# A change to a kernel

A Trainium2 kernel in raw Bass. Each change is traced through the code before it is run; then its result is given, and at the end why.

## The inputs

From the reference program:

~~~python
D_MODEL = 1024
BATCH = 1
SEQ = 1024
DEPTH = 1
N_META = 16
D_INNER = 2 * D_MODEL
D_ATTN = D_INNER // 4
D_CONV = D_INNER // 4
D_SSM = D_INNER // 2
ATTN_HEADS = 4
ATTN_QK_DIM = D_ATTN // (2 * ATTN_HEADS)
ATTN_V_DIM = 2 * ATTN_QK_DIM
SCONV_WIDTH = 3
SSM_HEAD_DIM = 64
SSM_HEADS = D_SSM // SSM_HEAD_DIM
SSM_GROUPS = 4
SSM_STATE = 128
SSM_CONV_WIDTH = 4
SSM_CONV_DIM = D_SSM + 2 * SSM_GROUPS * SSM_STATE
CHUNK = 128
N_PAD = CHUNK - N_META
NORM_EPS = 1e-5
MASK_VALUE = -1e30
IN_SPLIT_SIZES = (D_ATTN, D_ATTN, D_ATTN, D_ATTN,
                  D_CONV, D_CONV, D_CONV, D_CONV,
                  D_SSM, SSM_CONV_DIM, SSM_HEADS)
N_IN = sum(IN_SPLIT_SIZES)
IN_SPLIT_POINTS = tuple(int(s) for s in np.cumsum(IN_SPLIT_SIZES)[:-1])
kernel_name = "hybrid_diffattn_shortconv_ssd_meta"
_drawn_inputs = setup_inputs
def setup_inputs(seed: int = 0) -> dict:
    key = jax.random.key(seed)
    ks = jax.random.split(key, 16)
    nrm = jax.random.normal
    dt0 = jnp.exp(jax.random.uniform(ks[11], (DEPTH, SSM_HEADS), minval=math.log(1e-3), maxval=math.log(1e-1)))
    return {
        "x": nrm(ks[0], (BATCH, SEQ, D_MODEL), jnp.float32),
        "meta_tokens": nrm(ks[1], (N_META, D_MODEL), jnp.float32),
        "norm_w": 1.0 + 0.02 * nrm(ks[2], (DEPTH, D_MODEL), jnp.float32),
        "w_in": nrm(ks[3], (DEPTH, D_MODEL, N_IN), jnp.float32) * D_MODEL ** -0.5,
        "w_out": nrm(ks[4], (DEPTH, D_INNER, D_MODEL), jnp.float32) * D_INNER ** -0.5,
        "attn_lambda": 0.1 * nrm(ks[5], (DEPTH, 4, ATTN_QK_DIM), jnp.float32),
        "attn_norm_w": 1.0 + 0.02 * nrm(ks[6], (DEPTH, ATTN_V_DIM), jnp.float32),
        "sconv_w": nrm(ks[7], (DEPTH, SCONV_WIDTH, D_CONV), jnp.float32) * SCONV_WIDTH ** -0.5,
        "ssm_conv_w": nrm(ks[8], (DEPTH, SSM_CONV_WIDTH, SSM_CONV_DIM), jnp.float32) * SSM_CONV_WIDTH ** -0.5,
        "ssm_conv_b": 0.02 * nrm(ks[9], (DEPTH, SSM_CONV_DIM), jnp.float32),
        "ssm_a_log": jnp.log(jax.random.uniform(ks[10], (DEPTH, SSM_HEADS), minval=1.0, maxval=16.0)),
        "ssm_dt_bias": dt0 + jnp.log(-jnp.expm1(-dt0)),
        "ssm_d": 1.0 + 0.02 * nrm(ks[12], (DEPTH, SSM_HEADS), jnp.float32),
        "ssm_norm_w": 1.0 + 0.02 * nrm(ks[13], (DEPTH, D_SSM), jnp.float32),
        "final_norm_w": 1.0 + 0.02 * nrm(ks[14], (D_MODEL,), jnp.float32),
    }
def setup_inputs(seed=0):
    import zlib
    import numpy as np
    out = dict(_drawn_inputs(seed))
    spreads = {}
    factors = {'norm_w': 2.699,
     'attn_lambda': 23.9,
     'attn_norm_w': 64.0,
     'ssm_conv_b': 29.152,
     'ssm_d': 64.0,
     'ssm_norm_w': 39.976,
     'final_norm_w': 8.251}
    for name, (base, spread) in spreads.items():
        noise = np.random.default_rng([zlib.crc32(name.encode()), seed]).standard_normal(out[name].shape)
        drawn = base * np.exp(spread * noise) if base else spread * noise
        out[name] = __import__('jax').numpy.asarray(drawn.astype(out[name].dtype))
    for name, factor in factors.items():
        out[name] = (out[name] * factor).astype(out[name].dtype)
    return out
~~~

## The kernel

This version passes the check below. Parts that the changes do not touch are left out, as marked.

~~~python
import math
from contextlib import ExitStack
import numpy as np
import concourse.bass as bass
from concourse import mybir
F32 = mybir.dt.float32
F32R = mybir.dt.float32r
BF16 = mybir.dt.bfloat16
ALU = mybir.AluOpType
ACT = mybir.ActivationFunctionType
AX = mybir.AxisListType
P = 128
D = 1024
T = 1024
META = 16
L = META + T
PIECES = 3
PW = 348
LP = PIECES * PW
KD = D // P
N_IN = 7184
HEADS = 4
QK = 64
QB = T // P
CH = QB + 1
SH = 16
R = SH // HEADS
HD = 64
GW = R * HD
XB = 4
OB = 4
XT = D // P
KO = 2 * D // P
HALF = D // 2
EPS = 1e-5
LAM_INIT = 0.8 - 0.6 * math.exp(-0.3 * 0)
MASK = -1e30
O_TOP = 2.0 ** 64
C_Q, C_K, C_V, C_G, C_CB, C_CC, C_CH, C_GC = (512 * n for n in range(8))
C_Z, C_XS, C_B, C_C, C_DT = 4096, 5120, 6144, 6656, 7168
TILES = [(C_Q, P), (C_K, P), (C_V, P), (C_G, P), (C_XS, GW), (C_XS + P, GW), (C_B, P), (C_C, P),
         (C_Z, GW), (C_Z + P, GW), (C_CB, P), (C_CC, P), (C_CH, P), (C_GC, P)]
NT = len(TILES)
(TQ, TK, TV, TG, TXS0, TXS1, TB, TC, TZ0, TZ1, TCB, TCC, TCH, TGC) = range(NT)
PZ = TZ0 * PIECES
PPI = (NT - 2) * PIECES + QB
def first_piece(t):
    return t * PIECES if t <= TZ0 else PZ + QB + (t - TCB) * PIECES
def tile_of(p):
    return divmod(p, PIECES) if p < PZ else (TCB + (p - PZ - QB) // PIECES, (p - PZ - QB) % PIECES)
R_CW, R_CB, R_SW, R_SN, R_NW, R_AN, R_END = 0, 64, 80, 92, 100, 108, 109
def half_pieces(tiles, d):
    units = [[] for _ in range(len(tiles) * PIECES * 2)]
    tail = [[] for _ in range(6)]
    places = units + tail
    n = 0
    for t in tiles:
        units[n] += [("load", t + 2, d), ("split", t + 1, d)]
        if t == TXS0:
            units[n].append(("params", 0, d))
        for tc in range(PIECES):
            p = first_piece(t) + tc
            units[n].append(("project", (p, 0), d))
            units[n + 1] += [("project", (p, 1), d), ("piece", p, d)]
            n += 2
        if TXS0 <= t <= TC:
            for tap in range(4):
                places[n - 1 + tap].append(("taps", (t, tap), d))
            places[n + 3].append(("gate_taps", t, d))
        if t == TGC:
            for part in range(5):
                places[n - 1 + part].append(("conv", part, d))
    return units, tail
def ahead():
    out = [("load", 0, 1)]
    units = half_pieces([TQ, TK, TV], 1)[0]
    beside = {4: "dt", 7: "dt_cum", 9: "dt_stat", 11: "dt_row"}
    def pieces(n):
        for _ in range(n):
            at = len(done)
            if at in beside:
                out.append((beside[at], 0, 1))
            out.extend(units[at])
            done.append(at)
    done = []
    for r in range(-3, CH):
        if r == 0:
            out.append(("parameters", 0, 1))
        for name, lead in (("x_square", 3), ("x_mean", 2), ("x_power", 2), ("x_scale", 1), ("x_turn", 1), ("x_load", 1 + XB),
                           ("x_prod", 0), ("x_high", 0), ("x_low", 0)):
            if 0 <= r + lead < CH and not (name == "x_load" and r + lead < XB):
                out.append((name, r + lead, 1))
        if r == -1:
            out.append(("w_dt", 0, 1))
        if r == 1:
            out.append(("load", 1, 1))
            out.append(("lambda", 0, 1))
        if r == 2:
            out.append(("lambda_out", 0, 1))
        if r == 3:
            out.append(("split", 0, 1))
        if r == 5:
            out.append(("dt_piece", 0, 1))
            pieces(1)
        if r == 6:
            pieces(1)
        if r == 7:
            out.append(("dt_piece", 1, 1))
    out.append(("dt_piece", 2, 1))
    pieces(len(units) - len(done))
    return out
def schedule(last):
    out = []
    def add(name, arg=0, d=0):
        if not (last and d):
            out.append((name, arg, d))
    def ahead(name, t, d):
        add(name, t % NT, d + t // NT)
    def filler(units, slots):
        state = [0, 0.0]
        def fill(weight=1.0):
            state[1] += weight
            while state[0] < len(units) and state[0] < len(units) * state[1] / slots - 1e-9:
                emit(units[state[0]])
                state[0] += 1
        return fill
    def emit(unit):
        for name, arg, d in unit:
            if name in ("load", "split"):
                ahead(name, arg, d)
            else:
                add(name, arg, d)
# ... lines 133 to 219 left out
PAUSE = 4
ATT_FILL = (2, 2, 2, 2, 2, 2, 2, 2, 0)
SCAN_FILL = (1,) * 8 + (1.5, 1.5, 0)
LAST_FILL = (1,) * 9 + (0, 0)
BODY = schedule(False)
LAST = schedule(True)
AHEAD = ahead()
DVE_OWN = 82
class Chain:
    def __init__(self, sem, per):
        self.sem, self.per, self.base, self.n, self.before = sem, per, 0, 0, None
    def begin(self, i):
        if self.before is None:
            self.before = self.n
        self.base, self.n = self.before + i * self.per, 0
    def end(self):
        assert self.n == self.per, self.n
    def __call__(self, eng, ins):
        self.n += 1
        ins.then_inc(self.sem, 1)
        eng.wait_ge(self.sem, self.base + self.n)
def tiles_of(tc):
    return -(-(min((tc + 1) * PW, L) - META) // P) + 1
def token_cols(c):
    return (0, META) if c == 0 else (META + P * (c - 1), META + P * c)
def build(nc, x, meta_tokens, norm_w, w_in, w_out, attn_lambda, attn_norm_w, sconv_w, ssm_conv_w,
# ... lines 246 to 250 left out
    with ExitStack() as ctx:
        def sb(name, shape, dt=F32):
            return ctx.enter_context(nc.sbuf_tensor(name, shape, dt))
        def sem(name):
            return ctx.enter_context(nc.semaphore(name))
        u_hi = sb("u_hi", [P, KD, LP], F32R)
        u_lo = sb("u_lo", [P, KD, LP], F32R)
        w_raw = sb("w_raw", [P, 2, KD, P])
        w_hi = sb("w_hi", [P, 2, KD, P], F32R)
        w_lo = sb("w_lo", [P, 2, KD, P], F32R)
        work = sb("work", [P, 12528])
        taken = [0]
        def part(n):
            taken[0] += n
            return work[:, taken[0] - n:taken[0]]
        q_map = [part(LP), part(LP)]
        k_t = part(LP)
        v_t = part(LP)
        gate = part(LP)
        prob_flat = part(2 * L)
# ... lines 271 to 281 left out
        assert OB * T <= 4 * LP and OB * T + QB * D <= taken[0] <= 12528
        y_hi = u_hi[:, :, :].rearrange("p k n -> p (k n)")[:, 0:OB * T].rearrange("p (b n) -> p b n", b=OB)
        y_lo = u_lo[:, :, :].rearrange("p k n -> p (k n)")[:, 0:OB * T].rearrange("p (b n) -> p b n", b=OB)
        wo_raw = w_raw[:, :, :, :].rearrange("p b k n -> p (b k n)").rearrange("p (b n) -> p b n", b=OB)
        wo_hi = w_hi[:, :, :, :].rearrange("p b k n -> p (b k n)").rearrange("p (b n) -> p b n", b=OB)
# ... lines 287 to 321 left out
        rows = conv_g[:, 0:P]
        w_dt = conv_g[:, P:P + KD * SH].rearrange("p (k n) -> p k n", k=KD)
        par = sb("par", [P, R_END])
        par_cw = sb("par_cw", [P, 4, 4])
# ... lines 326 to 333 left out
        n_lam = sb("n_lam", [P, 1])
        wd_hi = sb("wd_hi", [P, KD, SH], F32R)
        wd_lo = sb("wd_lo", [P, KD, SH], F32R)
        dt_bias = conv_g[0:SH, 3 * P:3 * P + 1]
        a_bc = sb("a_bc", [P, SH])
# ... lines 339 to 344 left out
        def few(n):
            used[0] += n
            assert used[0] <= 128
            return small[:, used[0] - n:used[0]]
# ... lines 349 to 367 left out
        ps = ctx.enter_context(nc.psum_tensor("ps", [P, 8, 512], F32))
        pb = [ps[:, 0, :], ps[:, 1, :]]
        s_ps = ps[:, 2:5, :].rearrange("p b n -> p (b n)")
        t_ps = [ps[:, 5, :], ps[:, 6, :]]
        o_ps = ps[:, 7, :]
        x_ps = [ps[:, 2, :], ps[:, 3, :]]
        y_ps = [ps[:, 4, :], ps[:, 5, :]]
        st_ps = ps[:, 6, :]
        yt_ps = ps[:, 7, :]
        dt_ps = [ps[:, 4, :], ps[:, 7, :], ps[:, 4, :]]
        u_ps = [ps[:, 2:4, :].rearrange("p b n -> p (b n)"), ps[:, 5:7, :].rearrange("p b n -> p (b n)")]
        params_in = sem("params_in")
        x_in = [sem(f"x_in{b}") for b in range(XB)]
        consts = sem("consts")
        x_sq = sem("x_sq")
        x_ms = sem("x_ms")
        x_rs = sem("x_rs")
        x_n = sem("x_n")
        x_tr = sem("x_tr")
        u_prod = sem("u_prod")
        u_hi_ok = sem("u_hi_ok")
        u_lo_ok = sem("u_lo_ok")
        par_tr = sem("par_tr")
        par_ok = sem("par_ok")
        lam_sum = sem("lam_sum")
        lam_exp = sem("lam_exp")
        lam_row = sem("lam_row")
        lam_pe = sem("lam_pe")
        lam_ok = sem("lam_ok")
        dt_pe = sem("dt_pe")
        wd_hi_ok = sem("wd_hi_ok")
        wd_lo_ok = sem("wd_lo_ok")
        rows_in = sem("rows_in")
        dt_row_ok = sem("dt_row_ok")
        dt_tr = sem("dt_tr")
        dt_x = sem("dt_x")
        dt_e = sem("dt_e")
        adt_ok = sem("adt_ok")
        cum_pe = sem("cum_pe")
        acum_ok = sem("acum_ok")
        acum_tr = sem("acum_tr")
        acum_row = sem("acum_row")
        acum_st = sem("acum_st")
        stat_x = sem("stat_x")
# ... lines 412 to 460 left out
        y_gated = sem("y_gated")
# ... lines 462 to 491 left out
        def _(eng):
            def load_x(r):
                if r >= XB:
                    eng.wait_ge(x_tr, r - XB + 1)
                n = META if r == 0 else P
                src = meta_tokens if r == 0 else x_rows[(r - 1) * P:r * P, :]
                eng.dma_start(x_buf[r % XB][0:n, 0:D], src).then_inc(x_in[r % XB], 16)
            for guard in primed:
                eng.sem_inc(guard, 1)
# ... lines 501 to 520 left out
            def load_out(half, k, b):
                eng.dma_start(y_raw[:, b, :], y_dram[bass.ds(k * P, P), :]).then_inc(yw_in[b], 16)
                eng.dma_start(wo_raw[:, b, :], w_out_rows[bass.ds(k * P, P), half * HALF:(half + 1) * HALF]).then_inc(yw_in[b], 16)
            def iteration(i, steps):
                for step, a, d in steps:
                    it = i + d
                    if step == "load":
                        at, by = TILES[a]
                        eng.wait_ge(w_lo_ok, it * NT + a + 1)
                        eng.dma_start(w_raw[:, a % 2, :, :], w_in_t[:, :, bass.ds(it * by + at, P)]).then_inc(w_in_ok[a % 2], 16)
                    elif step == "x_load":
                        load_x(a)
                    elif step == "dt_row":
                        eng.wait_ge(acum_row, 1)
                        eng.dma_start(acum_dram, dt_rows).then_inc(acum_st, 16)
                    elif step == "store_attn":
                        eng.wait_ge(attn_ok, it * QB + QB + 1)
                        eng.dma_start(y_dram[bass.ds(it * P, P), :], gate[:, META:L]).then_inc(attn_st, 16)
                    elif step == "conv" and a == 4:
                        eng.wait_ge(convg_ok, it + 2)
                        eng.dma_start(y_dram[bass.ds(it * P + HEADS * P, P), :], conv_y[:, :]).then_inc(convg_st, 16)
                    elif step == "decay":
                        eng.wait_ge(seg_ok, it * QB + max(a - 2, 0) + 1)
                        eng.dma_start(acum_b[:, a % 2, :, :],
                                      acum_dram[bass.ds(it * R, R), a * P:(a + 1) * P].partition_broadcast(P)).then_inc(acum_in[a % 2], 16)
                    elif step == "store_ssm":
                        eng.wait_ge(ys_ok, it * QB + QB + 1)
                        for t in range(2):
                            eng.dma_start(y_dram[bass.ds(it * GW + (2 * HEADS + t) * P, P), :], ys[:, t, :]).then_inc(ssm_st, 16)
                    elif step == "out_load":
                        eng.wait_ge(attn_st, 16 * HEADS + 16)
                        eng.wait_ge(s_done, HEADS * 2 * QB + 1)
                        eng.wait_ge(v_tr, HEADS + 1)
                        eng.wait_ge(w_lo_ok, HEADS * NT + 2)
                        load_out(0, a, a)
# ... lines 556 to 560 left out
            def load_group(half, g):
                for b in range(OB):
                    n = half * KO + OB * g + b
                    eng.wait_ge(y_lo_ok, n - OB + 2)
                    eng.wait_ge(wo_lo_ok, n - OB + 2)
                    load_out(half, OB * g + b, b)
# ... lines 567 to 583 left out
        def _(eng):
# ... lines 585 to 598 left out
            eng.memset(m_half[:, :], -0.5).then_inc(consts, 1)
            eng.memset(u_hi[:, :, L:LP].bitcast(F32), 0.0).then_inc(consts, 1)
            eng.memset(u_lo[:, :, L:LP].bitcast(F32), 0.0).then_inc(consts, 1)
            eng.wait_ge(consts, 8)
            def power(n, to, of, rows_=P):
                return eng.tensor_tensor(to[0:rows_, n:n + 1], of[0:rows_, n:n + 1], m_half[0:rows_, :], ALU.pow)
            def low_w(n, b):
                eng.wait_ge(yw_hi, n + 1)
                eng.tensor_tensor(wo_lo[:, b, :], wo_raw[:, b, :], wo_hi[:, b, :].bitcast(F32), ALU.subtract).then_inc(wo_lo_ok, 1)
            def iteration(i, steps):
                for step, a, d in steps:
                    it = i + d
                    if step == "split":
                        eng.wait_ge(w_hi_ok, it * NT + a + 1)
                        eng.tensor_tensor(w_lo[:, a % 2, :, :], w_raw[:, a % 2, :, :],
                                          w_hi[:, a % 2, :, :].bitcast(F32), ALU.subtract).then_inc(w_lo_ok, 1)
                    elif step == "x_power":
                        eng.wait_ge(x_ms, a + 1)
                        power(a % XB, rs, ms, META if a == 0 else P).then_inc(x_rs, 1)
                    elif step == "w_dt":
                        eng.wait_ge(wd_hi_ok, 1)
                        eng.tensor_tensor(wd_lo[:, :, :], w_dt, wd_hi[:, :, :].bitcast(F32), ALU.subtract).then_inc(wd_lo_ok, 1)
                    elif step == "x_low":
                        ca, cb = token_cols(a)
                        src = (k_t, v_t)[a % 2][:, 0:KD * (cb - ca)].rearrange("p (k n) -> p k n", k=KD)
                        eng.wait_ge(u_hi_ok, a + 1)
                        eng.tensor_tensor(u_lo[:, :, ca:cb], src, u_hi[:, :, ca:cb].bitcast(F32), ALU.subtract).then_inc(u_lo_ok, 1)
                    elif step == "o_norm":
                        eng.wait_ge(o_ms_ok, it * QB + a + 2)
                        power(0, o_rs, o_ms).then_inc(o_rs_ok, 1)
                    elif step == "chunk" and a < CH - 1:
                        n = META if a == 0 else P
                        eng.wait_ge(xdt_ok, it * CH + a + 1)
                        eng.wait_ge(scan_done, it * CH + max(a - 1, 0) + 1)
                        eng.tensor_tensor(xdd[0:n, a % 2, :].rearrange("p (r d) -> p r d", r=R),
                                          xdt[0:n, a % 2, :].rearrange("p (r d) -> p r d", r=R),
                                          sg[0:n, 2, a, :].unsqueeze(2).to_broadcast([n, R, HD]), ALU.mult).then_inc(xdd_ok, 1)
                    elif step == "carry":
                        eng.wait_ge(state_ok, it * (CH - 1) + a + 1)
                        eng.tensor_tensor(state_d[:, :].rearrange("p (r d) -> p r d", r=R),
                                          state[:, :].rearrange("p (r d) -> p r d", r=R),
                                          sg[:, 4, a, :].unsqueeze(2).to_broadcast([P, R, HD]), ALU.mult).then_inc(sd_ok, 1)
                    elif step == "norm":
                        eng.wait_ge(z_ms_ok, it * QB + a + 1)
                        power(a % 2, z_rs, z_ms).then_inc(z_rs_ok, 1)
                    elif step == "out_split":
                        low_w(a, a)
            iteration(-1, AHEAD)
# ... lines 647 to 656 left out
        def _(eng):
            def high(n, b):
                eng.wait_ge(yw_in[b], (n - b) * (32 // OB) + 32)
                eng.copy(y_hi[:, b, :], y_raw[:, b, :])
                eng.copy(wo_hi[:, b, :], wo_raw[:, b, :]).then_inc(yw_hi, 1)
            def iteration(i, steps):
                for step, a, d in steps:
# ... lines 664 to 680 left out
                    elif step == "w_dt":
                        eng.wait_ge(params_in, 80)
                        eng.copy(wd_hi[:, :, :], w_dt).then_inc(wd_hi_ok, 1)
                    elif step == "x_high":
                        ca, cb = token_cols(a)
                        src = (k_t, v_t)[a % 2][:, 0:KD * (cb - ca)].rearrange("p (k n) -> p k n", k=KD)
                        eng.wait_ge(u_prod, a + 1)
                        eng.copy(u_hi[:, :, ca:cb], src).then_inc(u_hi_ok, 1)
                    elif step == "lambda":
                        eng.wait_ge(lam_sum, 1)
                        eng.activation(lam_s[:, 2:4], lam_s[:, 0:2], ACT.Exp).then_inc(lam_exp, 1)
                        eng.wait_ge(params_in, 80)
                        eng.activation(a_bc[:, :], a_bc[:, :], ACT.Exp).then_inc(lam_exp, 1)
                    elif step == "dt":
                        eng.wait_ge(dt_x, 1)
                        eng.activation(sp[:, 1, :], sp[:, 0, :], ACT.Abs).then_inc(dt_e, 1)
                        eng.wait_ge(dt_e, 1)
                        eng.activation(sp[:, 2, :], sp[:, 1, :], ACT.Exp, scale=-1.0).then_inc(dt_e, 1)
                    elif step == "dt_stat":
                        eng.wait_ge(stat_x, 1)
                        for n in (2, 3, 4):
                            ins = eng.activation(stat[:, n, :, :], stat[:, n, :, :], ACT.Exp)
                        ins.then_inc(stat_e, 1)
                    elif step == "piece":
                        t, tc = tile_of(a)
                        cols = slice(tc * PW, (tc + 1) * PW)
                        src = pb[a % 2][:, 0:PW]
                        if t not in (TK, TCH):
                            eng.wait_ge(piece_done, it * PPI + a + 2)
                        if t == TQ:
                            eng.wait_ge(s_done, it * 2 * QB + 1)
                            eng.mul(q_map[0][0:QK, cols], src[0:QK, :], QK ** -0.5)
                            eng.mul(q_map[1][QK:P, cols], src[QK:P, :], QK ** -0.5).then_inc(bank_free[a % 2], 1)
                        elif t == TV:
                            eng.wait_ge(v_tr, it + 1)
                            eng.copy(v_t[:, cols], src).then_inc(bank_free[a % 2], 1)
                        elif t == TCB:
                            eng.wait_ge(convg_ok, it + 1)
                            eng.copy(conv_b_s[:, cols], src).then_inc(bank_free[a % 2], 1)
                        elif t == TCC:
                            eng.wait_ge(convg_ok, it + 1)
                            eng.copy(conv_u[:, 2 + tc * PW:2 + (tc + 1) * PW], src).then_inc(bank_free[a % 2], 1)
                        elif t in (TG, TGC):
                            eng.activation(th_piece[:, a % 2, :], src, ACT.Tanh, scale=0.5).then_inc(th_ok, 1)
                        elif TXS0 <= t <= TC:
                            eng.wait_ge(raw_free, it * 4 + t - TXS0 + 1)
                            if t == TXS1:
                                eng.wait_ge(scan_done, it * CH + 1)
                            eng.copy(raws[(t - TXS0) % 2][:, 3 + tc * PW:3 + (tc + 1) * PW], src).then_inc(bank_free[a % 2], 1)
                    elif step == "gate_taps":
                        n = a - TXS0
# ... lines 732 to 807 left out
            def finish(t):
                eng.wait_ge(f_rs_ok, t + 1)
                eng.wait_ge(hw_ok, t + 1)
                eng.activation(h_res[:, t, 0:HALF], h_res[:, t, 0:HALF], ACT.Copy, scale=f_rs[:, t:t + 1]).then_inc(f0_ok, 1)
# ... lines 812 to 820 left out
        def _(eng):
# ... lines 822 to 829 left out
            def low_y(n, b):
                eng.wait_ge(yw_hi, n + 1)
                eng.tensor_tensor(y_lo[:, b, :], y_raw[:, b, :], y_hi[:, b, :].bitcast(F32), ALU.subtract).then_inc(y_lo_ok, 1)
            def iteration(i, steps):
                for step, a, d in steps:
                    it = i + d
                    if step == "parameters":
                        eng.wait_ge(par_tr, 1)
                        own(eng, eng.tensor_copy(par[:, :], o_ps[:, 0:R_END]))
                    elif step == "x_mean":
                        n = META if a == 0 else P
                        at = a % XB
                        eng.wait_ge(x_sq, a + 1)
                        if a >= XB:
                            eng.wait_ge(x_rs, a - XB + 1)
                        eng.tensor_scalar(ms[0:n, at:at + 1], ss[0:n, at:at + 1], 1.0 / D, EPS, ALU.mult, ALU.add).then_inc(x_ms, 1)
                    elif step == "x_scale":
                        n = META if a == 0 else P
                        at = a % XB
                        eng.wait_ge(x_rs, a + 1)
                        eng.tensor_scalar(x_buf[at][0:n, 0:D], x_buf[at][0:n, 0:D], rs[0:n, at:at + 1], None, ALU.mult).then_inc(x_n, 1)
                    elif step == "x_prod":
                        ca, cb = token_cols(a)
                        n = cb - ca
                        dst = (k_t, v_t)[a % 2][:, 0:KD * n].rearrange("p (k n) -> p k n", k=KD)
                        eng.wait_ge(x_tr, a + 1)
                        if a >= 2:
                            eng.wait_ge(u_lo_ok, a - 1)
                        eng.tensor_tensor(dst, u_ps[a % 2].rearrange("p (k n) -> p k n", k=KD)[:, :, 0:n],
                                          par[:, R_NW:R_AN].unsqueeze(2).to_broadcast([P, KD, n]), ALU.mult).then_inc(u_prod, 1)
                    elif step == "lambda":
                        own(eng, eng.tensor_scalar(a_norm[:, :], par[:, R_AN:R_END], 0.5 * (1.0 - LAM_INIT), None, ALU.mult))
                        eng.wait_ge(params_in, 80)
                        own(eng, eng.tensor_scalar(d_bc[:, :], d_bc[:, :], 0.5, None, ALU.mult))
                        own(eng, eng.tensor_tensor(lam_p[:, :, :], lam_in[:, 0:4:2, :], lam_in[:, 1:4:2, :], ALU.mult))
                        eng.tensor_reduce(lam_s[:, 0:2], lam_p[:, :, :], AX.X, ALU.add).then_inc(lam_sum, 1)
                    elif step == "lambda_out":
                        eng.wait_ge(lam_exp, 1)
                        own(eng, eng.tensor_tensor(lam_s[:, 4:5], lam_s[:, 2:3], lam_s[:, 3:4], ALU.subtract))
                        eng.tensor_scalar(lam_s[:, 5:6], lam_s[:, 4:5], LAM_INIT, -1.0, ALU.add, ALU.mult).then_inc(lam_row, 1)
                        eng.wait_ge(lam_pe, 1)
                        eng.tensor_copy(n_lam[:, :], o_ps[:, 0:1]).then_inc(lam_ok, 1)
                        eng.wait_ge(lam_ok, 1)
                    elif step == "dt_piece":
                        eng.wait_ge(dt_pe, a + 1)
                        eng.wait_ge(params_in, 80)
                        src = dt_ps[a]
                        lo = META if a == 0 else 0
                        hi = min(L - a * PW, PW)
                        at = a * PW + P - META
                        if a == 0:
                            eng.tensor_scalar(dt_rows[:, 0:META], src[0:SH, 0:META], dt_bias, None, ALU.add)
                        eng.tensor_scalar(dt_rows[:, at + lo:at + hi], src[0:SH, lo:hi], dt_bias, None, ALU.add).then_inc(dt_row_ok, 1)
                    elif step == "dt":
                        eng.wait_ge(dt_tr, 1)
                        eng.tensor_copy(sp[:, 0, :], dt_ps[0][:, 0:CH * SH]).then_inc(dt_x, 1)
# ... lines 886 to 899 left out
                        eng.scalar_tensor_tensor(sp[:, 4, :].rearrange("p (c h) -> p c h", c=CH), sp[:, 5, :].rearrange("p (c h) -> p c h", c=CH), -1.0,
                                                 a_bc[:, :].unsqueeze(1).to_broadcast([P, CH, SH]), ALU.mult, ALU.mult).then_inc(adt_ok, 1)
                    elif step == "dt_stat":
                        eng.wait_ge(cum_pe, 1)
                        eng.tensor_copy(stat[:, 1, :, :], o_ps[:, 0:CH * SH]).then_inc(acum_ok, 1)
                        eng.wait_ge(acum_ok, 1)
                        own(eng, eng.tensor_copy(stat[:, 4, :, :], o_ps[:, CH * SH:2 * CH * SH]))
                        own(eng, eng.tensor_copy(stat[:, 3, :, :], stat[:, 1, :, :]))
                        eng.tensor_tensor(stat[:, 2, :, :], stat[:, 4, :, :], stat[:, 1, :, :], ALU.subtract).then_inc(stat_x, 1)
                    elif step == "dt_row":
                        eng.wait_ge(acum_tr, 1)
                        eng.tensor_copy(dt_rows[:, 0:4 * P], ps[0:SH, 5, :])
                        eng.tensor_copy(dt_rows[:, 4 * P:8 * P], ps[0:SH, 6, :])
                        eng.tensor_copy(dt_rows[:, 8 * P:9 * P], ps[0:SH, 7, 0:P]).then_inc(acum_row, 1)
                        eng.wait_ge(stat_e, 1)
                        own(eng, eng.tensor_scalar(stat[:, 2:4, :, :], stat[:, 2:4, :, :], 0.5, None, ALU.mult))
# ... lines 916 to 932 left out
                    elif step == "piece":
                        t, tc = tile_of(a)
                        cols = slice(tc * PW, (tc + 1) * PW)
                        src = pb[a % 2][:, 0:PW]
                        done = bank_free[a % 2]
                        if t == TK:
                            eng.wait_ge(piece_done, it * PPI + a + 2)
                            eng.wait_ge(s_done, it * 2 * QB + 1)
                            eng.tensor_copy(k_t[:, cols], src).then_inc(done, 1)
                        elif t == TG:
                            eng.wait_ge(attn_st, it * 16 + 16)
                            eng.wait_ge(th_ok, it * 6 + tc + 1)
                            eng.scalar_tensor_tensor(gate[:, cols], th_piece[:, a % 2, :], 1.0, src, ALU.add, ALU.mult).then_inc(done, 1)
                        elif t == TCH:
                            eng.wait_ge(piece_done, it * PPI + a + 2)
                            eng.wait_ge(bank_free[(a - PIECES) % 2], it * (PPI // 2) + (a - PIECES) // 2 + 2)
                            c2 = slice(2 + tc * PW, 2 + (tc + 1) * PW)
                            eng.tensor_tensor(conv_u[:, c2], src, conv_u[:, c2], ALU.mult).then_inc(done, 1)
                        elif t == TGC:
                            eng.wait_ge(th_ok, it * 6 + 3 + tc + 1)
                            eng.scalar_tensor_tensor(conv_g[:, cols], th_piece[:, a % 2, :], 1.0, src, ALU.add, ALU.mult).then_inc(done, 1)
                    elif step == "taps":
                        t, j = a
                        n = t - TXS0
                        dst = (xs[:, 0, :], xs[:, 1, :], b_t, c_t)[n]
                        src = raws[n % 2]
                        if j == 0:
                            for b in range(2):
                                eng.wait_ge(bank_free[b], it * (PPI // 2) + (PIECES * (t + 1) + 1 - b) // 2 + 1)
                            own(eng, eng.tensor_scalar(dst, src[:, 0:LP], par_cw[:, 0, n:n + 1], par_cb[:, n:n + 1], ALU.mult, ALU.add))
                        else:
                            ins = eng.scalar_tensor_tensor(dst, src[:, j:j + LP], par_cw[:, j, n:n + 1], dst, ALU.mult, ALU.add)
                            if j < 3:
                                own(eng, ins)
# ... lines 967 to 1008 left out
                    elif step == "attn_out":
                        eng.wait_ge(o_tr, it * QB + a + 1)
                        ca, cb = token_cols(a + 1)
                        eng.scalar_tensor_tensor(gate[:, ca:cb], o_ps[:, 2 * P:3 * P], a_norm[:, 0:1], gate[:, ca:cb],
                                                 ALU.mult, ALU.mult).then_inc(attn_ok, 1)
                    elif step == "conv":
# ... lines 1015 to 1024 left out
                    elif step == "decay":
                        eng.wait_ge(acum_in[a % 2], it * 64 + 16 * ((a + 1) // 2))
                        eng.wait_ge(scan_done, it * CH + max(a - 1, 0) + 1)
                        for r in range(R):
                            ins = eng.tensor_scalar(lmat[:, a % 2, r, :], acum_b[:, a % 2, r, :], sg[:, 1, a, r:r + 1], 0.0,
                                                    ALU.subtract, ALU.min)
                        ins.then_inc(seg_ok, 1)
                    elif step == "chunk":
# ... lines 1033 to 1089 left out
            def add_bank(half, t):
                eng.wait_ge(out_bank, half * QB + t + 1)
                h = h_res[:, t, half * HALF:(half + 1) * HALF]
                eng.tensor_tensor(h, ps[:, t, :], h, ALU.add).then_inc(h_ok, 1)
# ... lines 1094 to 1110 left out
            def finish(t):
                eng.wait_ge(f_rs_ok, t + 1)
                eng.scalar_tensor_tensor(h_res[:, t, HALF:D], h_res[:, t, HALF:D], f_rs[:, t:t + 1], w_fin[:, HALF:D], ALU.mult, ALU.mult).then_inc(f_ok, 1)
# ... lines 1114 to 1124 left out
        def _(eng):
            def turn(dst, src, n=P):
                return eng.transpose(dst, src, ident[0:n, 0:n])
            eng.wait_ge(consts, 8)
            def project(dst, m, cols, wh, wl, ks=range(KD)):
                terms = [(wh, u_hi), (wh, u_lo), (wl, u_hi)]
                for k in ks:
                    for n, (w, u) in enumerate(terms):
                        ins = eng.matmul(dst, w[:, k, 0:m], u[:, k, cols], start=(k == 0 and n == 0), stop=(k == KD - 1 and n == 2))
                return ins
            def multiply(n, b, t, first, last):
                terms = [(y_hi, wo_hi), (y_hi, wo_lo), (y_lo, wo_hi)]
                for m, (y, w) in enumerate(terms):
                    ins = eng.matmul(ps[:, t, :], y[:, b, t * P:(t + 1) * P], w[:, b, :], start=(first and m == 0),
                                     stop=(last and m == 2), skip_group_check=True)
                return ins
            def out_tile(n, b, half, first, banks=range(QB)):
                eng.wait_ge(y_lo_ok, n + 2)
                eng.wait_ge(wo_lo_ok, n + 2)
                for t in banks:
                    if first and half == 1:
                        eng.wait_ge(h_ok, t + 1)
                    ins = multiply(n, b, t, first, False)
                if banks[-1] == QB - 1:
                    ins.then_inc(out_k, 1)
            def iteration(i, steps):
                for step, a, d in steps:
                    it = i + d
                    if step == "project":
                        p, h = a
                        t, tc = tile_of(p)
                        if (tc, h) == (0, 0):
                            eng.wait_ge(w_lo_ok, it * NT + t + 3)
                        if steps is AHEAD and h == 0:
                            eng.wait_ge(u_lo_ok, tiles_of(tc))
                        if h == 0:
                            eng.wait_ge(bank_free[p % 2], it * (PPI // 2) + p // 2 + 1)
                        ins = project(pb[p % 2][:, 0:PW], P, slice(tc * PW, (tc + 1) * PW), w_hi[:, t % 2], w_lo[:, t % 2],
                                      range(h * KD // 2, (h + 1) * KD // 2))
                        if h == 1:
                            ins.then_inc(piece_done, 1)
                    elif step == "x_turn":
                        n = META if a == 0 else P
                        eng.wait_ge(x_n, a + 1)
                        if a >= 2:
                            eng.wait_ge(u_prod, a - 1)
                        for k in range(KD):
                            ins = turn(u_ps[a % 2][:, k * P:k * P + n], x_buf[a % XB][0:n, k * P:(k + 1) * P], n)
                        ins.then_inc(x_tr, 1)
                    elif step == "dt_piece":
                        if a == 0:
                            eng.wait_ge(wd_lo_ok, 1)
                        if a == 1:
                            eng.wait_ge(lam_ok, 1)
                        if a == 2:
                            eng.wait_ge(dt_row_ok, 1)
                        eng.wait_ge(u_lo_ok, tiles_of(a))
                        project(dt_ps[a][0:SH, 0:PW], SH, slice(a * PW, (a + 1) * PW), wd_hi, wd_lo).then_inc(dt_pe, 1)
                    elif step == "dt":
                        eng.wait_ge(dt_row_ok, PIECES)
                        for c in range(CH):
                            ins = turn(dt_ps[0][:, c * SH:(c + 1) * SH], dt_rows[:, c * P:(c + 1) * P], SH)
                        ins.then_inc(dt_tr, 1)
                    elif step == "parameters":
                        eng.wait_ge(rows_in, 96)
                        turn(o_ps[:, 0:R_END], rows[0:R_END, :], R_END).then_inc(par_tr, 1)
                    elif step == "lambda_out":
                        eng.wait_ge(lam_row, 1)
                        eng.matmul(o_ps[:, 0:1], ones[0:1, :], lam_s[0:1, 5:6], start=True, stop=True).then_inc(lam_pe, 1)
                    elif step == "dt_cum":
                        eng.wait_ge(adt_ok, 1)
                        eng.wait_ge(lam_ok, 1)
                        eng.matmul(o_ps[:, 0:CH * SH], tri[:, :], sp[:, 4, :], start=True, stop=True)
                        eng.matmul(o_ps[:, CH * SH:2 * CH * SH], ones[:, :], sp[:, 4, :], start=True, stop=True).then_inc(cum_pe, 1)
                    elif step == "dt_row":
                        eng.wait_ge(acum_ok, 1)
                        eng.wait_ge(stat_x, 1)
                        for c in range(CH):
                            ins = turn(ps[0:SH, 5 + c // 4, (c % 4) * P:(c % 4 + 1) * P], stat[:, 1, c, :])
                        ins.then_inc(acum_tr, 1)
                    elif step == "turn_v":
# ... lines 1206 to 1210 left out
                        for n in range(QB):
                            turn(t_ps[n // 4][:, (n % 4) * P:(n % 4 + 1) * P], v_t[:, META + n * P:META + (n + 1) * P])
                        turn(o_ps[0:META, 0:P], v_t[:, 0:META]).then_inc(v_tr, 1)
                    elif step == "scores":
                        s, m = a
# ... lines 1216 to 1221 left out
                        eng.wait_ge(exp_ok, n + 1)
                        qa, qb = token_cols(s + 1)
                        q = q_map[m][:, qa:qb]
                        for at in range(0, (s + 1) * P, 512):
                            w = min(512, (s + 1) * P - at)
                            last = at + w == (s + 1) * P
                            eng.matmul(s_ps[:, at:at + w], q, k_t[:, META + at:META + at + w], start=True, stop=not last)
                            if last:
                                eng.matmul(s_ps[:, s * P:(s + 1) * P], ident_b[:, :], mask_b[:, :], start=False, stop=True)
                        eng.matmul(s_ps[:, (s + 1) * P:(s + 1) * P + META], q, k_t[:, 0:META], start=True, stop=True).then_inc(s_done, 1)
                    elif step == "turn":
                        eng.wait_ge(mix_ok, it * QB + a + 2)
# ... lines 1234 to 1251 left out
                    elif step == "chunk":
                        n = META if a == 0 else P
                        ca, cb = token_cols(a)
                        b = a % 2
                        if a == 0:
# ... lines 1257 to 1260 left out
                        for t in range(2):
                            turn(x_ps[b][0:n, t * P:(t + 1) * P], xs[:, t, ca:cb])
                        ins = turn(x_ps[b][0:n, 2 * P:3 * P], b_t[:, ca:cb])
                        if a > 0:
                            ins = eng.matmul(x_ps[b][:, 3 * P:4 * P], b_t[:, ca:cb], c_t[:, ca:cb], start=True, stop=True)
                        ins.then_inc(x_done, 1)
                    elif step == "z":
                        p = PZ + a - 1
                        ca, cb = token_cols(a)
                        if a == 1:
                            eng.wait_ge(w_lo_ok, it * NT + TZ1 + 2 + 1)
                        eng.wait_ge(bank_free[p % 2], it * (PPI // 2) + p // 2 + 1)
                        terms = [(u_hi, w_hi), (u_hi, w_lo), (u_lo, w_hi)]
                        for k in range(KD):
                            for n, (u, w) in enumerate(terms):
                                ins = eng.matmul(pb[p % 2][:, 0:GW], u[:, k, ca:cb], w[:, :, k, :], start=(k == 0 and n == 0), stop=(k == KD - 1 and n == 2))
                        ins.then_inc(piece_done, 1)
                    elif step == "scan":
                        n = META if a == 0 else P
                        ca, cb = token_cols(a)
                        b = a % 2
                        if a == 0:
                            eng.wait_ge(attn_ok, it * QB + QB + 1)
                        if a > 0:
                            eng.wait_ge(y_gated, it * QB + max(a - 2, 0) + 1)
                            eng.wait_ge(g_ok, it * QB + a + 1)
                            for r in range(R):
                                eng.matmul(y_ps[b][:, r * HD:(r + 1) * HD], lmat[:, b, r, :], xdt[:, b, r * HD:(r + 1) * HD], start=True, stop=True)
                            eng.wait_ge(state_ok, it * (CH - 1) + a + 1)
                            ins = eng.matmul(y_ps[b][:, GW:2 * GW], c_t[:, ca:cb], state[:, :], start=True, stop=True)
                        if a < CH - 1:
                            eng.wait_ge(xdd_ok, it * (CH - 1) + a + 2)
                            eng.wait_ge(x_free, it * CH + a + 2)
                            ins = eng.matmul(st_ps[:, 0:GW], b_n[0:n, b, :], xdd[0:n, b, :], start=True, stop=True)
                        ins.then_inc(scan_done, 1)
                    elif step == "out_begin":
                        for b in range(2):
                            eng.wait_ge(bank_free[b], HEADS * PPI // 2 + 1)
                        eng.wait_ge(x_free, HEADS * CH + 1)
                        for b in range(2):
                            out_tile(b, b, 0, b == 0, range(QB // 2))
                    elif step == "ssm_out":
                        eng.wait_ge(y_n_ok, it * QB + a)
                        eng.wait_ge(ys_ok, it * QB + a - 1 + 1)
                        turn(yt_ps[:, 0:P], y_n[:, a % 2, 0:P])
                        turn(yt_ps[:, P:2 * P], y_n[:, a % 2, P:2 * P]).then_inc(y_tr, 1)
            iteration(-1, AHEAD)
            with eng.Fori(0, HEADS - 1) as i:
                iteration(i, BODY)
            iteration(HEADS - 1, LAST)
            eng.wait_ge(y_gated, HEADS * QB + 1)
            eng.wait_ge(ys_ok, HEADS * QB + 1)
            for half in range(2):
                for b in range(OB):
                    out_tile(half * KO + b, b, half, b == 0, range(QB // 2 if half == 0 and b < 2 else 0, QB))
                with eng.Fori(1, KO // OB - 1) as g:
                    for b in range(OB):
                        out_tile(half * KO + OB * g + b, b, half, False)
                at = (half + 1) * KO - OB
                for b in range(OB - 2):
                    out_tile(at + b, b, half, False)
                eng.wait_ge(y_lo_ok, at + OB + 1)
                eng.wait_ge(wo_lo_ok, at + OB + 1)
                for t in range(QB):
                    for b in range(OB - 2, OB):
                        ins = multiply(at + b, b, t, False, b == OB - 1)
                    ins.then_inc(out_bank, 1)
_INS = ["x", "meta_tokens", "norm_w", "w_in", "w_out", "attn_lambda", "attn_norm_w", "sconv_w", "ssm_conv_w",
        "ssm_conv_b", "ssm_a_log", "ssm_dt_bias", "ssm_d", "ssm_norm_w", "final_norm_w"]
def kernel(**inputs):
# ... lines 1331 to 1334 left out
    for name in _INS:
        a = np.ascontiguousarray(inputs[name])
        arrays[f"in_{name}"] = a
        args.append(nc.dram_tensor(f"in_{name}", a.shape, mybir.dt.from_np(a.dtype), kind="ExternalInput").ap())
    args.append(nc.dram_tensor("out_0", (1, T, D), F32, kind="ExternalOutput").ap())
    args.append(nc.dram_tensor("y_scratch", (2 * D, T), F32, kind="Internal").ap())
    args.append(nc.dram_tensor("acum_scratch", (SH, CH * P), F32, kind="Internal").ap())
# ... lines 1342 to 1345 left out
~~~

## The check

Each version is built for the chip and then run in the instruction-level simulator with its race detector on. The run must end, and the outputs must be finite and agree with the reference within bounds. A version can fail by a data race, a semaphore race, a deadlock, NaN or inf, wrong values, a read of memory that it has not written, or a refusal by the build. The simulator fills memory that was never written with NaN and refuses most reads of bytes that still belong to an earlier tile.

## Change 1, to the kernel above

~~~diff
--- before.py
+++ after.py
@@ -74,7 +74,7 @@
 def ahead():
     out = [("load", 0, 1)]
     units = half_pieces([TQ, TK, TV], 1)[0]
-    beside = {4: "dt", 7: "dt_cum", 9: "dt_stat", 11: "dt_row"}
+    beside = {5: "dt", 8: "dt_cum", 10: "dt_stat", 12: "dt_row"}
     def pieces(n):
         for _ in range(n):
             at = len(done)
@@ -83,11 +83,11 @@
             out.extend(units[at])
             done.append(at)
     done = []
-    for r in range(-3, CH):
+    for r in range(-3, CH + 1):
         if r == 0:
             out.append(("parameters", 0, 1))
         for name, lead in (("x_square", 3), ("x_mean", 2), ("x_power", 2), ("x_scale", 1), ("x_turn", 1), ("x_load", 1 + XB),
-                           ("x_prod", 0), ("x_high", 0), ("x_low", 0)):
+                           ("x_low", -1), ("x_prod", 0), ("x_high", 0)):
             if 0 <= r + lead < CH and not (name == "x_load" and r + lead < XB):
                 out.append((name, r + lead, 1))
         if r == -1:
@@ -106,6 +106,7 @@
             pieces(1)
         if r == 7:
             out.append(("dt_piece", 1, 1))
+    pieces(2)
     out.append(("dt_piece", 2, 1))
     pieces(len(units) - len(done))
     return out
@@ -387,6 +388,7 @@
         u_prod = sem("u_prod")
         u_hi_ok = sem("u_hi_ok")
         u_lo_ok = sem("u_lo_ok")
+        u_lo2_ok = sem("u_lo2_ok")
         par_tr = sem("par_tr")
         par_ok = sem("par_ok")
         lam_sum = sem("lam_sum")
@@ -622,7 +624,8 @@
                         ca, cb = token_cols(a)
                         src = (k_t, v_t)[a % 2][:, 0:KD * (cb - ca)].rearrange("p (k n) -> p k n", k=KD)
                         eng.wait_ge(u_hi_ok, a + 1)
-                        eng.tensor_tensor(u_lo[:, :, ca:cb], src, u_hi[:, :, ca:cb].bitcast(F32), ALU.subtract).then_inc(u_lo_ok, 1)
+                        ks = slice(0, KD // 2)
+                        eng.tensor_tensor(u_lo[:, ks, ca:cb], src[:, ks], u_hi[:, ks, ca:cb].bitcast(F32), ALU.subtract).then_inc(u_lo_ok, 1)
                     elif step == "o_norm":
                         eng.wait_ge(o_ms_ok, it * QB + a + 2)
                         power(0, o_rs, o_ms).then_inc(o_rs_ok, 1)
@@ -855,8 +858,15 @@
                         eng.wait_ge(x_tr, a + 1)
                         if a >= 2:
                             eng.wait_ge(u_lo_ok, a - 1)
+                            eng.wait_ge(u_lo2_ok, a - 1)
                         eng.tensor_tensor(dst, u_ps[a % 2].rearrange("p (k n) -> p k n", k=KD)[:, :, 0:n],
                                           par[:, R_NW:R_AN].unsqueeze(2).to_broadcast([P, KD, n]), ALU.mult).then_inc(u_prod, 1)
+                    elif step == "x_low":
+                        ca, cb = token_cols(a)
+                        src = (k_t, v_t)[a % 2][:, 0:KD * (cb - ca)].rearrange("p (k n) -> p k n", k=KD)
+                        eng.wait_ge(u_hi_ok, a + 1)
+                        ks = slice(KD // 2, KD)
+                        eng.tensor_tensor(u_lo[:, ks, ca:cb], src[:, ks], u_hi[:, ks, ca:cb].bitcast(F32), ALU.subtract).then_inc(u_lo2_ok, 1)
                     elif step == "lambda":
                         own(eng, eng.tensor_scalar(a_norm[:, :], par[:, R_AN:R_END], 0.5 * (1.0 - LAM_INIT), None, ALU.mult))
                         eng.wait_ge(params_in, 80)
@@ -1157,6 +1167,7 @@
                             eng.wait_ge(w_lo_ok, it * NT + t + 3)
                         if steps is AHEAD and h == 0:
                             eng.wait_ge(u_lo_ok, tiles_of(tc))
+                            eng.wait_ge(u_lo2_ok, tiles_of(tc))
                         if h == 0:
                             eng.wait_ge(bank_free[p % 2], it * (PPI // 2) + p // 2 + 1)
                         ins = project(pb[p % 2][:, 0:PW], P, slice(tc * PW, (tc + 1) * PW), w_hi[:, t % 2], w_lo[:, t % 2],
@@ -1179,6 +1190,7 @@
                         if a == 2:
                             eng.wait_ge(dt_row_ok, 1)
                         eng.wait_ge(u_lo_ok, tiles_of(a))
+                        eng.wait_ge(u_lo2_ok, tiles_of(a))
                         project(dt_ps[a][0:SH, 0:PW], SH, slice(a * PW, (a + 1) * PW), wd_hi, wd_lo).then_inc(dt_pe, 1)
                     elif step == "dt":
                         eng.wait_ge(dt_row_ok, PIECES)
@@ -1305,6 +1317,7 @@
                         turn(yt_ps[:, 0:P], y_n[:, a % 2, 0:P])
                         turn(yt_ps[:, P:2 * P], y_n[:, a % 2, P:2 * P]).then_inc(y_tr, 1)
             iteration(-1, AHEAD)
+            eng.wait_ge(acum_row, 1)
             with eng.Fori(0, HEADS - 1) as i:
                 iteration(i, BODY)
             iteration(HEADS - 1, LAST)
~~~

### Trace

1. Hunks in order.
- `beside` moves `dt`, `dt_cum`, `dt_stat`, `dt_row` from half-units 4, 7, 9, 11 to 5, 8, 10, 12.
- The round loop gains r = 9 (CH = 9). `x_low` gets lead -1 and stands before `x_prod`.
- `pieces(2)` comes before `dt_piece` 2.
- New semaphore `u_lo2_ok`.
- Gpsimd `x_low` handles k 0:4 of `u_lo`.
- Vector `x_prod` also waits `u_lo2_ok`. A new vector `x_low` writes `u_lo` k 4:8 from `k_t`/`v_t` and `u_hi`.
- PE `project` (ahead only) and `dt_piece` wait `u_lo2_ok`.
- PE waits `acum_row` >= 1 before the Fori.

2. Coverage of `x_low`. With lead -1 the test `0 <= r - 1 < CH` gives a = 0 at r = 1 and a = 8 at r = 9. At r = 9 every other name has lead >= 0, so r + lead >= 9 and nothing else is emitted. The special rounds (-1, 0, 1, 2, 3, 5, 6, 7) are untouched. Nine tiles are done, with k 0:4 on gpsimd and k 4:8 on vector. `KD` = 8, so the halves tile the buffer. Columns end at `token_cols(8)` = (912, 1040); the memset covers 1040:1044. All of `u_lo` has a writer.

3. Does vector `x_low` see its inputs? It waits `u_hi_ok` >= a+1. Scalar `x_high` increments that after `wait_ge(u_prod, a + 1)`, and `x_prod` raises `u_prod` on completion. So vector's own earlier write to `src` is ordered through scalar and back, with no reliance on same-engine order. For a = 3, `u_hi_ok` >= 4 means tiles 0 to 3.

4. Can `x_prod` overwrite `src` too early? `x_prod` a writes `(k_t, v_t)[a % 2]`, last used by tile a-2. It waits `u_lo_ok` >= a-1 and `u_lo2_ok` >= a-1. For a = 2 both need 1, i.e. tile 0; for a = 8 both need 7, tiles 0 to 6. Each semaphore has one incrementing engine. Is `u_lo_ok` primed, which would weaken this? `tiles_of(0)` = ceil(332/128)+1 = 4, exactly tiles 0 to 3 (cols 0 to 400), so the counts fit an unprimed semaphore. The `primed` list is left out, but the diff does not alter it.

5. Deadlock in the rounds. Vector order in round r: `x_mean` r+2, `x_scale` r+1, `x_low` r-1, `x_prod` r.
- `x_prod` r needs gpsimd `x_low` r-2, emitted in round r-1 after `x_power` r+1. That needs `x_ms` from vector round r-1, already past.
- `x_low` r-1 needs scalar `x_high` r-1, in round r-1 after `x_square` r+2. That square needs the load of tile r+2, whose `x_tr` wait is on `x_turn` r-2, PE round r-3.
- PE `x_turn` r+1 needs `x_n` r+2 (vector `x_scale` r+1, before `x_low` and `x_prod` in round r) and `u_prod` >= r, i.e. `x_prod` r-1.
All edges point backwards or to an earlier place in the round.

6. The early projections.
- PE round 5: `dt_piece` 0 waits 4, so `x_low` 3, emitted in round 4 on both engines. Vector's `dt_piece` 0 in round 5 then waits `dt_pe` 1 after its own `x_low` 4. It closes.
- PE round 7: `dt_piece` 1 waits `tiles_of(1)` = 6+1 = 7, so `x_low` 6, in round 7. Vector emits it before its `dt_piece` 1, which waits `dt_pe` 2. Had `x_low` stood later than `dt_piece` 1, this would be a cycle; it stands earlier. Gpsimd has no wait on `dt_pe`.
- Unit 2, `project (1,0)`, needs 7 again. `dt_piece` 2 needs 9; vector `x_low` 8 is in round 9, before vector `dt_piece` 2.

7. New place of units 2 and 3. Project p=1 writes bank 1. Its `bank_free[1]` wait is 0+0+1, the initial value. Scalar piece 1 (TQ) writes `q_map` cols 348:696. `x_buf`'s declaration is left out, so could that alias it? PE issued `x_turn` 8 in round 7, before `project (1,1)`. The PSUM page says matmuls start and complete in program order, so the last read of `x_buf` precedes `piece_done` for p=1.

8. Reuse of `k_t` by piece 3 (TK, vector, unit 7). Gpsimd `x_low` 8 reads `k_t`. Piece 3 waits `piece_done` >= 5, and PE reached p=3 only after p=2, where `tiles_of(2)` = 8+1 = 9 on both semaphores. All `x_low` work is complete. `v_t` is written by scalar from unit 13 on, behind the same PE waits.

9. The shifted dt chain.
- PE now: unit 2, unit 3, `dt_piece` 2, unit 4, `dt`, unit 5, 6, 7, `dt_cum`, 8, 9, 10 after `dt_stat`, 11, `dt_row`, 12 on.
- Bank 4: `dt_piece` 2 waits `dt_row_ok` 1 (piece 0 drained); `dt` waits 3.
- Bank 7: `dt_cum` waits `adt_ok`, which follows `dt` and so all `dt_row_ok`. `dt_row` waits `acum_ok` and `stat_x`, so vector has finished reading `o_ps`. The last `stat_x` instruction reads `stat`; the `o_ps` copy to `stat[:,4]` was closed by `own`.
- Scalar order: piece 0, piece 1, `dt`, piece 2. `dt` needs vector's `dt_x`, from PE `dt`, which needs only earlier units. Unit 8 on PE (p=4) needs `bank_free[0]` >= 3, i.e. piece 2 after scalar `dt`; scalar `dt` rests on `dt_x`. No loop. The unprinted middle of vector `dt` is unchanged.
- Sync: `dt_row` now precedes load 4 (unit 12) and waits `acum_row`. That comes from vector after PE `dt_row`, which needs neither load 4 nor split 3. Load 3 is in unit 6, earlier.

10. PSUM banks 5 to 7 at the loop entry. PE `dt_row` transposes into them and vector reads them. With `dt_row` at 11, vector's piece 5 (TK, unit 11) followed these reads, and its `bank_free[1]` ordered PE behind them at p=7. At 12 no vector piece follows in the ahead part, since TV is scalar's. So could `turn_v` in the body write `t_ps` (5, 6) and `o_ps` (7) under vector's reads? The line `eng.wait_ge(acum_row, 1)` before the Fori answers it: `acum_row` is raised by the last copy, of bank 7.
Are the first two copies (banks 5 and 6) covered by the third's increment? They are earlier on the Vector queue, which the Trainium skill (PSUM page) calls strict FIFO. The page on VectorE warns only of a later read of fresh data, and says the next op starts after the pipe empties when held; it does not give a completion rule for this. The same increment already stands for `dt_rows` at the DMA store, so the grouping is not new. Units 12 to 17 on PE touch only banks 0 and 1.

11. The remaining effect of `acum_row`: it reaches 1 once, with a single incrementing site, so two waiters at >= 1 are unambiguous. PE issues its own `dt_row` before this wait, so it cannot block itself. Vector then waits `stat_e`, raised by scalar `dt_stat` at 10.

12. Legality. Vector `tensor_tensor` of `[P, 4, n]` SBUF operands starting at partition 0, with an F32R output, matches vector's `low_y` form. `src[:, ks]` is partial indexing of a three-dimensional view and leaves the last dim whole. No operand is in PSUM. The `own` counts are untouched, as `x_low` does not use `own` and the ahead part is counted as `before`. One more semaphore is taken from the 256 on the core, of which some are reserved. The arithmetic is the same subtraction.

13. Other readers of `u_lo`: `project` in the body and `z` have no `u_lo` wait, but run on PE after p=2's wait for 9 on both. Left-out lines that might wait `u_lo_ok` cannot be judged.

14. Weighing. No printed line gives a cycle or an unordered pair. The riskiest new access is the body's write of banks 5 to 7 after the later `dt_row`; the added `eng.wait_ge(acum_row, 1)` closes it. Next is `x_prod` overwriting `src` under vector's half, closed by `eng.wait_ge(u_lo2_ok, a - 1)`. The forecast is a pass, with residual doubt in the left-out lines of vector's `dt` and the body's opening.

Verdict before the run: it passes the check (chance of passing: 88 in 100).

### Result

The version passed the check.

## Why change 1 passed

A near version failed with a data race:

~~~text
PsumBankConflict: PSUM bank conflict (core 0): PE WRITE(ps) and the earlier DVE READ(ps) both use PSUM bank 5, partitions 0-31, and nothing orders them: the earlier instruction is DVE instruction #81 and engine PE is only synchronized with DVE instructions through #80.
Prior Instruction I-2307 : DVE TensorCopy wait:S[acum_tr]>=1 out=[dt.float32@work_set+9388:[[12528, 16], [1, 512]]] in=[dt.float32@ps_set+2560:[[4096, 16], [1, 512]]] 
[cut]
~~~

From that version to this one:

~~~diff
--- before.py
+++ after.py
@@ -1318,4 +1318,5 @@
                         turn(yt_ps[:, P:2 * P], y_n[:, a % 2, P:2 * P]).then_inc(y_tr, 1)
             iteration(-1, AHEAD)
+            eng.wait_ge(acum_row, 1)
             with eng.Fori(0, HEADS - 1) as i:
                 iteration(i, BODY)
~~~

The place most easily broken is the hand-over of banks 5 to 7 at the loop entry. PE `dt_row` transposes into them, and DVE copies them out to `dt_rows`.

`dt_row` used to stand before half-unit 11, which holds `piece` 5. That TK copy runs on DVE and raises `bank_free[1]`. PE waits for that count at p = 7, so DVE's three copies, issued before it, were already covered. With `12: "dt_row"`, piece 5 comes before the copies. The remaining pieces 6 to 8 are TV, which the scalar engine drains, so none of their waits covers the copies.

The near version lacks only `eng.wait_ge(acum_row, 1)`. Its message names DVE #81, a TensorCopy waiting on `acum_tr`. It reads `ps_set+2560`, which is element 5 × 512 and therefore bank 5, while PE is synchronised only through #80. The matching line is `eng.tensor_copy(dt_rows[:, 0:4 * P], ps[0:SH, 5, :])`. The PE write is not named in what is printed; likely it is a `turn_v` transpose into `t_ps`. The third copy raises `acum_row`, so the added wait orders PE behind all three.

The split `x_low` holds too: `x_prod` waits a-1 on both semaphores, and the first reads of each column range wait `tiles_of` on both. The message and the PSUM page both make two engines in one bank and quadrant a conflict.

The trace in hindsight. The forecast was right. Step 10 decided it: it found that moving `dt_row` to 12 takes away the cover of piece 5, and it named the added wait. The near run confirms that reasoning for bank 5; banks 6 and 7 are not named in the printed part.



Step 10 took `turn_v` as the next PE writer, which rests on left-out lines of `schedule`; the cut message leaves it likely. Its doubt whether the last copy's increment covers the first two is settled for the checker by the pass, not for the chip. Step 4 inferred that `u_lo_ok` is unprimed from the counts, since `primed` is left out, and step 7 left the place of `x_buf` open. The pass shows no fault there in the simulator.

To carry over. When a step that drains PSUM is moved past another step of the same engine, check whether that other step's semaphore was what ordered PE's next write to those banks, and look for a wait that replaces it.
